# A change to a kernel

A Trainium2 kernel in raw Bass. Each change is traced through the code before it is run; then its result is given, and at the end why.

## The inputs

From the reference program:

~~~python
D_MODEL = 1024
BATCH = 1
SEQ = 512
DEPTH = 1
EPS = 1e-6
NEG = -1e30
A_HEADS = 8
A_KV_HEADS = 2
A_HEAD_DIM = 64
WINDOW = 128
BLOCK = 128
N_BUCKETS = 32
MAX_DISTANCE = 128
B_HEADS = 8
Q_LORA = 384
KV_LORA = 256
NOPE_DIM = 64
ROPE_DIM = 32
V_DIM = 64
ROPE_THETA = 10000.0
A_WIDTH = A_HEADS * A_HEAD_DIM
B_WIDTH = B_HEADS * V_DIM
MIX_WIDTH = A_WIDTH + B_WIDTH
IN_SPLITS = (A_WIDTH, A_KV_HEADS * A_HEAD_DIM, A_KV_HEADS * A_HEAD_DIM, Q_LORA, KV_LORA, ROPE_DIM)
IN_WIDTH = sum(IN_SPLITS)
N_EXPERTS = 16
EXPERT_FF = 1024
CAPACITY_FACTOR = 2
GRID_W = 64
CTX_LEN = 256
N_MIXERS = 2
A_HEADS_2 = 4
A_DK = 128
A_DV = 256
N_DIR = 2
CHUNK = 64
D_FF = 2816
A_PROJ = 2 * A_HEADS_2 * A_DK + A_HEADS_2 * A_DV + D_MODEL + 2 * N_DIR * A_HEADS_2
N_A = sum(1 for i in range(DEPTH) if i % N_MIXERS == 0)
N_B = DEPTH - N_A
_drawn_inputs = setup_inputs
def setup_inputs(seed=0):
    out = dict(first_inputs(seed))
    for name, value in second_inputs(seed + 1).items():
        if name != "x":
            out[name + "_2"] = value
    return out
def setup_inputs(seed=0):
    import zlib
    import numpy as np
    out = dict(_drawn_inputs(seed))
    spreads = {}
    factors = {'a_sink': 8.0,
     'b_mod_2': 3.183,
     'g_mix_2': 3.853,
     'g_ffn_2': 5.35,
     'a_head_gain_2': 8.0,
     'f_b_conv_2': 8.0}
    for name, (base, spread) in spreads.items():
        noise = np.random.default_rng([zlib.crc32(name.encode()), seed]).standard_normal(out[name].shape)
        drawn = base * np.exp(spread * noise) if base else spread * noise
        out[name] = __import__('jax').numpy.asarray(drawn.astype(out[name].dtype))
    for name, factor in factors.items():
        out[name] = (out[name] * factor).astype(out[name].dtype)
    return out
~~~

## The kernel

This version passes the check below. Parts that the changes do not touch are left out, as marked.

~~~python
from contextlib import ExitStack
import math
import numpy as np
# ... lines 4 to 9 stand in the diff
P = 128
S = 512
D = 1024
NT = S // P
KD = D // P
HALF = 512
AH, AKV, AD = 8, 2, 64
CQ, CKV, ROPE, NOPE, VD = 384, 256, 32, 64, 64
BH, BW = 8, 96
# ... lines 19 to 21 left out
NEXP, CAP, PAIRS = 16, 64, 8
# ... lines 23 to 26 left out
CTXN = 256
NCT = CTXN // P
ALLN = CTXN + S
FF = 2816
NF = FF // P
GRID = 64
# ... lines 33 to 36 left out
XR = 24576
PERS = 28672
T16 = 33280
Z = 37376
QKV = 43136
SPARE = 51328
WORDS = 53190
SHARED = {
# ... lines 45 to 49 left out
    "pe_mlstm": "pe_cb pe_Ms pe_Mt pe_Mo pe_ga pe_yT pe_w2",
    "pe_ffn": "pe_hF pe_up pe_dn",
    "act_stats": "ssq1 rs1s zsq st_s sqB st2s sqO rO2 ssq2 rs2s ssq3 rs3s rsMs ssq4 rs4s ssq5 rs5s",
    "act_front": "csil xT_a z_a zc qT_a kz",
    "act_window": "Ae Aes ptA_a oTa modrow",
    "act_latent": "qb_a kv_a kr_ready qh Be ptB oTb",
# ... lines 56 to 62 stand in the diff
    "dve_window": "As negA esA0 Aden Arec Ap ptA_d",
    "dve_latent": "qb_d kv_d kr0 krr_t krr k_ready qrr_t q_ready mc gcols kh negB Brec Bp",
# ... lines 65 to 71 stand in the diff
    def __init__(self, nc, ctx, known):
        self.nc, self.ctx, self.known = nc, ctx, known
        self.sems, self.count, self.here = {}, {}, {}
    def sem(self, name):
        name = SEM_OF.get(name, name)
        if name not in self.sems:
            self.sems[name] = self.ctx.enter_context(self.nc.semaphore(name))
        return self.sems[name]
    def inc(self, name, key=0, by=1):
        shared = SEM_OF.get(name, name)
        self.count[shared] = self.count.get(shared, 0) + by
        self.here[name, key] = self.count[shared]
        return self.sem(name), by
    def at(self, name, key=0):
        return self.sem(name), self.value(name, key)
    def value(self, name, key):
        assert not self.known or (name, key) in self.known, (name, key)
# ... lines 89 to 94 left out
    def loop(self, i, name, key=0):
        n = self.per_pass(name)
        return self.sem(name), i * n + (n + self.value(name, key))
    def before(self, i, name, key=0):
        return self.sem(name), i * self.per_pass(name) + self.value(name, key)
# ... lines 100 to 103 left out
def constants():
    ident = np.eye(P, dtype=np.float32)
    slot = np.tile(np.arange(CAP, dtype=np.float32), (P, 1))
# ... lines 107 to 115 left out
    bucket = np.where(rel > 0, 16, 0) + np.where(n < 8, n, np.minimum(large, 15))
    inside = n <= 128
    hot = np.zeros((P, S), np.float32)
    hot[bucket[inside], np.nonzero(inside)[0]] = 1.0
    outside = np.tile(np.where(inside, 0.0, NEG).astype(np.float32), (P, 1))
    return np.ascontiguousarray(np.concatenate([ident, slot, slotc, *rot], axis=1)), \
        np.ascontiguousarray(np.concatenate([hot, outside], axis=1))
C_LN1, C_CQ, C_CKV, C_OA, C_OB, C_GMIX, C_GFFN, C_BMOD, C_C, C_CC = 0, 8, 11, 13, 17, 21, 29, 37, 85, 93
C_CONV, C_BCONV, C_HG, C_AQ, C_AK, C_BQN, C_BKN, C_BG = 0, 66, 88, 96, 97, 98, 99, 100
def program(nc, I, out, known):
    bvec_dram = nc.dram_tensor("bias_rows_dram", (AH, P, S), F32, kind="Internal").ap()
    ctx = ExitStack()
# ... lines 128 to 134 stand in the diff
            v = SB[:, off:off + n]
            if len(shape) == 2:
                return v.rearrange("p (a b) -> p a b", a=shape[0])
# ... lines 138 to 143 stand in the diff
        def small(*shape):
            v = sb(where[0], *shape)
            where[0] += int(np.prod(shape))
            return v
        ident, slot_row, slot_col, cosT, sinT = small(P), small(CAP), small(1), small(4, 16), small(4, 16)
        vrow = small(2, P)
        COL_AT = where[0]
        col1, col2 = small(P), small(P)
# ... lines 152 to 157 left out
        ssq, rs = small(16), small(16)
# ... lines 159 to 162 left out
        mc = small(2, 48)
        gs1, gs2, gsc = small(8), small(8), small(8)
        wr = small(KD, 16)
        wg = small(KD, 16)
        sm4 = small(8)
        aff = small(NT, 16)
        posT = small(NT, 16)
        tmp64 = small(NT, 16)
# ... lines 171 to 177 stand in the diff
        w_qb = sb(W_QB, 3, 768)
        w_kvb = sb(W_KVB, 2, 1024)
        w_o = sb(W_O, KD, D)
        w_mod = sb(0, 3, 3072)
        x_res = sb(XR, NT, D)
        xT = sb(T16, KD, S)
        junk = sb(QKV + 7168, D)
        zsq = sb(XR, NT, QKW)
        zqk = sb(Z, NT, QKW)
        zr = sb(Z + NT * QKW, NT, ZR)
        cqT = sb(Z, 5, S)
        qTa = sb(QKV, 4, S)
        kz = sb(QKV + 2048, 4, S)
        bias = sb(QKV + 4096, AH, 384)
# ... lines 192 to 210 left out
        pos_row = sb(QKV + 7168, 2, S)
        sel, posr = pos_row[0:16, 0, :], pos_row[0:16, 1, :]
        ring = sb(RING, RINGN, 2, D)
        xeT = sb(T16, KD, P)
        onehot = sb(T16 + 1024, NT, P)
        GT = sb(T16 + 1536, S)
        posb = sb(T16 + 2048, S)
        ye = sb(T16 + 2560, D)
        sil = sb(QKV, 2, S)
        act = sb(QKV + 1024, 2, S)
        actT = sb(QKV + 2048, 2, 4, P)
        big = sb(0, 3, KD, HALF)
        vm = sb(12288, 6, D)
# ... lines 224 to 230 stand in the diff
        Mn = sb(QKV + 6912, 2, S)
        gates = sb(Z, 5, ALLN)
        osig = sb(Z, NT, D)
        xs = sb(T16, NT, D)
        ym = sb(T16, NT, D)
        cb = [sb(Z + 4096, 2, ALLN), sb(SPARE, 2, ALLN)]
        dw = sb(QKV, 6, ALLN)
        ptM = sb(QKV + 4608, 2, ALLN)
        negM, floor = (v.rearrange("p (n d h) -> p n d h", n=NT, d=2) for v in (negA, sumA))
        rM, dM = mxA, sm4
        hF = sb(QKV + 4096, KD, S)
        bmrow = sb(QKV + 4096, 2, D)
        PERS_cols = SB[:, COL_AT:COL_AT + 2 * P]
# ... lines 244 to 256 stand in the diff
        @block.tensor
        def _(pe):
            owner = {}
            turn = [0]
            def claim(b, *freed_by):
# ... lines 262 to 265 left out
            def nb(key, *freed_by, banks=8):
                b = turn[0] % banks
                turn[0] += 1
                bank_of[key] = claim(b, *freed_by)
                return b
            pe.wait_ge(*at("const_in"))
            pe.wait_ge(*at("vec_in", "last"))
# ... lines 273 to 288 left out
            for half in range(2):
                for k in range(KD):
                    if half == 0:
                        pe.wait_ge(*at("xT_" + "da"[k % 2], k))
# ... lines 293 to 302 left out
            for j in range(10):
                freed = ("qT_" + "da"[j % 2], j) if j < 4 else ("kz", 3) if j == 4 else ("cT", j - 5)
                b = nb(("T", j), freed)
                for t in range(NT):
# ... lines 307 to 310 left out
                    src = zqk[:, t, j * P:(j + 1) * P] if j < 5 else zr[:, t, (j - 4) * P:(j - 3) * P]
# ... lines 312 to 319 left out
            def a_scores(b):
                n, g = divmod(b, 2)
                lo, hi = keys(n)
                for i in range(4):
                    h = 4 * g + i
                    x = nb(("As", b, i), ("As", (b, i)), banks=5)
                    pe.matmul(bank(x, (hi - lo + 1) * P), qTa[:, h // 2, n * P:(n + 1) * P],
                              kz[:, 2 * g + h % 2, lo * P:(hi + 1) * P], start=True, stop=True).then_inc(*inc("pe_As", (b, i)))
# ... lines 328 to 342 left out
            for b in range(8):
                n, g = divmod(b, 2)
                lo, hi = keys(n)
# ... lines 346 to 455 left out
            for name, src, need in (("lgT", posr, "lg"), ("posT", posr, "pos")):
                x = nb(name, ("lgm" if name == "lgT" else name, 0))
                if name == "posT":
                    x2 = nb("affT", ("affT", 0))
# ... lines 460 to 572 left out
            for hf in range(2):
                pe.wait_ge(*at(f"big{(2 + hf) % 3}", 2 + hf))
                for tt in range(6):
                    x = nb(("v", hf, tt), ("v_" + "da"[tt % 2], (hf, tt)))
                    for k in range(KD):
                        src = hcT[:, k, tt * P:(tt + 1) * P] if tt < 2 else hT[:, k, (tt - 2) * P:(tt - 1) * P]
# ... lines 579 to 581 left out
            pe.wait_ge(*at("Mn", "last"))
# ... lines 583 to 586 left out
            for hf in range(2):
                pe.wait_ge(*at(f"big{(4 + hf) % 3}", 4 + hf))
# ... lines 589 to 617 left out
            pe.wait_ge(*at("cn", "last"))
# ... lines 619 to 641 left out
            for n in range(4):
                r, j = divmod((4, 5, 10, 11)[n], 4)
                x = nb(("ga", n), ("ga", n))
                pe.matmul(bank(x), ident[:, 32 * j:32 * j + 1].broadcast_to([P, P]), modrow[:, r, :], start=True, stop=True).then_inc(*inc("pe_ga", n))
            for k in range(KD):
                x = nb(("yT", k), ("yT_" + "da"[k % 2], k))
                for t in range(NT):
                    pe.wait_ge(*at("yn", t))
                    tr = pe.transpose(bank(x)[:, t * P:(t + 1) * P], ym[:, t, k * P:(k + 1) * P], ident)
                tr.then_inc(*inc("pe_yT", k))
            for hf in range(2):
                pe.wait_ge(*at(f"big{(6 + hf) % 3}", 6 + hf))
                for t in range(NT):
                    x = nb(("w2", hf, t), ("x2", (hf, t)))
                    for k in range(KD):
                        pe.wait_ge(*at("yT_" + "da"[k % 2], k))
# ... lines 658 to 690 stand in the diff
            def copy(o, i_, scale=1.0, bias=0.0):
                return act_(o, i_, ACT.Identity, bias=bias, scale=scale)
            eng.wait_ge(*at("csil0"))
            eng.wait_ge(*at("cols"))
            for v in range(2):
                a = act_(csil[:, :, v], col1[:, C_C + 8 * v:C_C + 8 * v + 8], ACT.Silu)
            a.then_inc(*inc("csil"))
            for t in range(NT):
# ... lines 699 to 701 left out
                act_(junk, x_res[:, t, :], ACT.Square, accum_out=ssq[:, t:t + 1]).then_inc(*inc("ssq1", t))
            for k in range(1, KD, 2):
                eng.wait_ge(*at("pe_xT", k))
                copy(xT[:, k, :], bank(k), scale=col1[:, C_LN1 + k:C_LN1 + k + 1]).then_inc(*inc("xT_a", k))
            eng.wait_ge(*at("rs1e"))
            act_(rs[:, 0:4], rs[:, 0:4], ACT.Sqrt).then_inc(*inc("rs1s"))
            eng.wait_ge(*at("rs1"))
            for t in range(NT):
# ... lines 710 to 712 left out
                copy(zr[:, t, 0:2 * ZCH - QKW], b[:, QKW - ZCH:ZCH], scale=rs[:, t:t + 1]).then_inc(*inc("z_a", (t, 1)))
            for t in range(NT):
# ... lines 715 to 720 left out
                act_(junk[:, 640:672], zr[:, t, 768:800], ACT.Square, scale=ROPE ** -0.5,
                     accum_out=st[:, t, 12:13]).then_inc(*inc("zsq", t))
# ... lines 723 to 725 left out
            for t in range(NT):
                copy(zr[:, t, 128:512], zr[:, t, 128:512], scale=st[:, t, 10:11])
                copy(zr[:, t, 512:768], zr[:, t, 512:768], scale=st[:, t, 11:12]).then_inc(*inc("zc", t))
            eng.wait_ge(*at("qcols"))
            for j in (1, 3):
                eng.wait_ge(*at("pe_T", j))
                copy(qTa[:, j, :], bank(bank_of["T", j]), scale=qcolA).then_inc(*inc("qT_a", j))
            eng.wait_ge(*at("pe_T", 4))
            eng.wait_ge(*at("kz0"))
            for n in range(4):
                g, e = divmod(n, 2)
                copy(kz[64 * e:64 * e + 64, n, :], bank(bank_of["T", 4])[64 * g:64 * g + 64, :],
                     scale=col2[64 * g:64 * g + 64, C_AK:C_AK + 1]).then_inc(*inc("kz", n))
            def a_exp(b):
                eng.wait_ge(*at("negA", b))
                for i in range(4):
                    x = 4 * b + i
                    t_ = pA[:, 4 * (b % 2) + i, 0:a_width(b)]
                    act_(t_, t_, ACT.Exp, bias=negA[:, x:x + 1], accum_out=sumA[:, x:x + 1]).then_inc(*inc("Ae", (b, i)))
# ... lines 745 to 747 left out
            for b in range(8):
# ... lines 749 to 752 left out
                for i in (1, 3):
# ... lines 754 to 756 left out
                    copy(ptA[:, i, 0:w], bank(bank_of["At", b, i], w)).then_inc(*inc("ptA_a", (b, i)))
# ... lines 758 to 760 left out
            for r in range(3):
                eng.wait_ge(*at("pe_mod", 15))
                copy(modrow[:, r, :], bank(5 + r)).then_inc(*inc("modrow", r))
            for t in range(NT):
                eng.wait_ge(*at("pe_qb", (t, 0)))
                copy(qb[:, t, 0:384], bank(bank_of["qb", t, 0], 384)).then_inc(*inc("qb_a", t))
                eng.wait_ge(*at("pe_kv", (t, 0)))
                src = bank(bank_of["kv", t, 0]).rearrange("p (h w) -> p h w", w=P)
# ... lines 769 to 785 left out
            def b_q(h):
# ... lines 787 to 789 left out
                copy(qkh[0:BW, 2 * (h % 2), :], PS[0:BW, bank_of["bT", h, 0] * HALF:(bank_of["bT", h, 0] + 1) * HALF],
                     scale=qcolB[0:BW, :]).then_inc(*inc("qh", h))
            def b_exp(u):
# ... lines 793 to 795 left out
                act_(pB[:, u % 3, :], bank(bank_of["Bs", u]), ACT.Exp, bias=negB[:, u:u + 1],
                     accum_out=sumB[:, u:u + 1]).then_inc(*inc("Be", u))
# ... lines 798 to 874 left out
            for k in range(1, KD, 2):
                eng.wait_ge(*at("pe_hcT", k))
                copy(hcT[:, k, :], bank(bank_of["hcT", k], CTXN), scale=gsc[:, k:k + 1], bias=mc[:, 1, k:k + 1]).then_inc(*inc("hcT_a", k))
            eng.wait_ge(*at("gabs"))
            act_(gates[0:36, 2, :], gates[0:36, 2, :], ACT.Exp, scale=-1.0).then_inc(*inc("gexp"))
            eng.wait_ge(*at("gexp"))
            act_(gates[0:36, 2, :], gates[0:36, 2, :], ACT.Ln, bias=1.0).then_inc(*inc("gln"))
            for h in range(MH):
                eng.wait_ge(*at("pe_kl", h))
                copy(kTm[:, h, CTXN:ALLN], bank(bank_of["kl", h]), scale=MDK ** -0.5).then_inc(*inc("kl", h))
                eng.wait_ge(*at("pe_kc", h))
                copy(kTm[:, h, 0:CTXN], bank(bank_of["kc", h], CTXN), scale=MDK ** -0.5).then_inc(*inc("kc", h))
            for hf in range(2):
                for tt in (1, 3, 5):
                    eng.wait_ge(*at("pe_v", (hf, tt)))
                    copy(vm[:, tt, hf * HALF:(hf + 1) * HALF], bank(bank_of["v", hf, tt])).then_inc(*inc("v_a", (hf, tt)))
# ... lines 891 to 895 left out
            eng.wait_ge(*at("cn", "last"))
            for hf in range(2):
                for t in range(NT):
                    eng.wait_ge(*at("pe_o", (hf, t)))
                    act_(osig[:, t, hf * HALF:(hf + 1) * HALF], bank(bank_of["o", hf, t]), ACT.Sigmoid).then_inc(*inc("osig", (hf, t)))
            def m_cb(h):
                for d in range(2):
                    eng.wait_ge(*at("pe_cb", (h, d)))
                    copy(cb[h % 2][:, d, :], PS[:, 6 * HALF + 256:8 * HALF]).then_inc(*inc("cb", (h, d)))
            def m_decay(u):
# ... lines 906 to 911 left out
                L, lo = CTXN + (n + 1) * P, CTXN + n * P
# ... lines 913 to 918 left out
                act_(f[:, lo:L], f[:, lo:L], ACT.Exp, bias=negM[:, n, 0, h:h + 1]).then_inc(*inc("Df", u))
                eng.wait_ge(*at("Dbm", u))
                act_(b[:, lo:L], b[:, lo:L], ACT.Exp, bias=negM[:, n, 1, h:h + 1]).then_inc(*inc("Db", u))
            def m_y(u):
# ... lines 923 to 928 left out
                copy(ym[:, n, h * MDV:(h + 1) * MDV], b).then_inc(*inc("ym", u))
# ... lines 930 to 932 left out
            for u in range(16):
# ... lines 934 to 938 left out
                L, lo = CTXN + (n + 1) * P, CTXN + n * P
                if n < 3:
                    copy(m_[:, L:ALLN], b[:, L:ALLN], scale=rM[:, 2 * u + 1:2 * u + 2])
                copy(m_[:, 0:L], f[:, 0:L], scale=rM[:, 2 * u:2 * u + 1]).then_inc(*inc("Mp_a", u))
# ... lines 943 to 945 left out
                copy(ptM[:, u % 2, 0:384], bank(4, 384)).then_inc(*inc("ptM_a", u))
# ... lines 947 to 950 left out
            m_y(15)
            eng.wait_ge(*at("rsMe"))
            act_(rs, rs, ACT.Sqrt).then_inc(*inc("rsMs"))
            for k in range(1, KD, 2):
                eng.wait_ge(*at("pe_yT", k))
# ... lines 956 to 978 stand in the diff
        @block.vector
        def _(eng):
            ve = nc.vector
            def mean_eps(o, i_, n):
                return ve.tensor_scalar(o, i_, 1.0 / n, EPS, ALU.mult, ALU.add)
# ... lines 984 to 989 left out
            ve.tensor_tensor(bvec[0:AH, :], PS[0:AH, HALF:2 * HALF], outside[0:AH, :], ALU.add).then_inc(*inc("bvec"))
# ... lines 991 to 1004 left out
            mean_eps(rs[:, 0:4], ssq[:, 0:4], D).then_inc(*inc("rs1e"))
            eng.wait_ge(*at("rs1s"))
            ve.reciprocal(rs[:, 0:4], rs[:, 0:4]).then_inc(*inc("rs1"))
            eng.wait_ge(*at("rs1"))
            for t in range(NT):
                eng.wait_ge(*at("pe_z", (t, 0)))
                ve.tensor_scalar(zqk[:, t, 0:ZCH], bank(bank_of["z", t, 0], ZCH), rs[:, t:t + 1], None, ALU.mult).then_inc(*inc("z_d", (t, 0)))
                eng.wait_ge(*at("pe_z", (t, 2)))
                ve.tensor_scalar(zr[:, t, 2 * ZCH - QKW:ZR], bank(bank_of["z", t, 2], ZCH), rs[:, t:t + 1], None, ALU.mult).then_inc(*inc("z_d", (t, 2)))
# ... lines 1014 to 1018 left out
            ve.tensor_scalar(st, st, EPS, None, ALU.add).then_inc(*inc("st_e"))
# ... lines 1020 to 1033 left out
            def a_soft1(b):
                n, g = divmod(b, 2)
                lo = max(0, n - 1) - (n - 1)
# ... lines 1037 to 1049 left out
                ve.tensor_tensor(esA[:, x], sink[:, 4 * g:4 * g + 4], negA[:, x], ALU.add).then_inc(*inc("esA0", b))
# ... lines 1051 to 1070 left out
            for t in range(NT):
# ... lines 1072 to 1074 left out
                src = bank(bank_of["kv", t, 1]).rearrange("p (h w) -> p h w", w=P)
# ... lines 1076 to 1115 left out
            for r in range(3):
                eng.wait_ge(*at("pe_mc", r))
                src = bank(bank_of["mc", r]).rearrange("p (q j w) -> p j q w", q=4, j=4)
# ... lines 1119 to 1256 left out
            for name, lo, n in (("gl", CTXN, S), ("gc", 0, CTXN)):
                eng.wait_ge(*at("pe_" + name))
                x = bank_of[name] * HALF
                for q in range(4):
                    d = q % 2
                    src = PS[32 * q:32 * q + 4, x:x + n]
                    dst = gates[32 * d:32 * d + 4, q // 2, lo:lo + n]
# ... lines 1264 to 1273 left out
            ve.tensor_tensor(CC, IT, BC, ALU.subtract).then_inc(*inc("cc"))
            eng.wait_ge(*at("cc"))
            ve.tensor_tensor_scan(TM, CC, CC, 0.0, ALU.max, ALU.max).then_inc(*inc("mm"))
            ve.tensor_copy(cn[0:36, :], CC)
            eng.wait_ge(*at("mm"))
            ve.tensor_tensor(BC, BC, TM, ALU.add).then_inc(*inc("bm"))
# ... lines 1280 to 1283 left out
            ve.tensor_copy(Mn[32:36, 1, :], gates[32:36, 3, CTXN:ALLN][:, ::-1]).then_inc(*inc("Mn", "last"))
            ve.tensor_copy(cn[32:36, 0:CTXN], gates[32:36, 4, 0:CTXN][:, ::-1])
            ve.tensor_copy(cn[32:36, CTXN:ALLN], gates[32:36, 4, CTXN:ALLN][:, ::-1]).then_inc(*inc("cn", "last"))
# ... lines 1287 to 1298 left out
            def m_weights(u):
# ... lines 1300 to 1303 left out
                L, lo = CTXN + (n + 1) * P, CTXN + n * P
# ... lines 1305 to 1309 left out
                ve.tensor_tensor_reduce(w_[:, lo:ALLN], w_[:, lo:ALLN], s_[:, lo:ALLN], 1.0, 0.0, ALU.mult, ALU.add, dM[:, 2:3]).then_inc(*inc("Mw", u))
                eng.wait_ge(*at("Mw", u))
                ve.tensor_tensor(dM[:, 1:2], dM[:, 1:2], dM[:, 2:3], ALU.add).then_inc(*inc("Mw1", u))
# ... lines 1313 to 1320 left out
            for u in range(16):
                n = u % 4
                w_, m_ = dw[:, 3 * (u % 2) + 1, :], dw[:, 3 * (u % 2) + 2, :]
                lo = CTXN + n * P
# ... lines 1325 to 1328 left out
                ve.scalar_tensor_tensor(m_[:, lo:lo + P], w_[:, lo:lo + P], r, m_[:, lo:lo + P], ALU.mult, ALU.add).then_inc(*inc("Mp_d", u))
# ... lines 1330 to 1336 left out
            ve.tensor_scalar(rs, ssq, EPS, None, ALU.add).then_inc(*inc("rsMe"))
            eng.wait_ge(*at("rsMs"))
            ve.reciprocal(rs, rs).then_inc(*inc("rsM"))
            eng.wait_ge(*at("rsM"))
            for t in range(NT):
                for h in range(MH):
                    v = ym[:, t, h * MDV:(h + 1) * MDV]
                    a = ve.scalar_tensor_tensor(v, v, rs[:, 4 * t + h:4 * t + h + 1], osig[:, t, h * MDV:(h + 1) * MDV], ALU.mult, ALU.mult)
                a.then_inc(*inc("yn", t))
            eng.wait_ge(*at("bmod_in"))
            for n in range(4):
                eng.wait_ge(*at("pe_ga", n))
                g, c = n // 2, slice((n % 2) * HALF, (n % 2 + 1) * HALF)
                ve.tensor_tensor(ga_b[:, g, c], bank(bank_of["ga", n]), bmrow[:, g, c], ALU.add).then_inc(*inc("ga", n))
# ... lines 1351 to 1363 stand in the diff
                mean_eps(rs[:, c], ssq[:, c], D).then_inc(*inc(name + "e", name_key[0]))
                eng.wait_ge(*at(name + "s", name_key[0]))
                ve.reciprocal(rs[:, c], rs[:, c]).then_inc(*inc(name, name_key[0]))
                eng.wait_ge(*at(name, name_key[0]))
            name_key = [0]
            last = {}
            eng.wait_ge(*at("ga", 3))
# ... lines 1371 to 1403 stand in the diff
            eng.wait_ge(*at("vrow0"))
            v1, v2 = vrow[:, 0, :], vrow[:, 1, :]
            def rows(dst, r, name, n):
                eng.dma_start(dst[r:r + n, :], I[name].rearrange("a (r c) -> (a r) c", c=P)).then_inc(*inc("vec_in", "last", 16))
            rows(v1, C_LN1, "ln1_g", 8)
# ... lines 1409 to 1416 left out
            eng.dma_start(v1[C_CC:C_CC + 8, :], I["c_ctx_2"].rearrange("(r c) -> r c", c=P)).then_inc(*inc("vec_in", "last", 16))
            eng.dma_start(v2[C_CONV:C_CONV + 66, :], I["f_w_conv_2"].rearrange("a k (r c) -> (a k r) c", c=P)).then_inc(*inc("vec_in", "last", 16))
            rows(v2, C_BCONV, "f_b_conv_2", NF)
            rows(v2, C_HG, "a_head_gain_2", 8)
            for r, name in ((C_AQ, "a_q_norm_g"), (C_AK, "a_k_norm_g")):
                for e in range(2):
                    eng.dma_start(v2[r:r + 1, 64 * e:64 * e + 64], I[name]).then_inc(*inc("vec_in", "last", 16))
            eng.dma_start(v2[C_BQN:C_BQN + 1, 0:64], I["b_qn_g"]).then_inc(*inc("vec_in", "last", 16))
            eng.dma_start(v2[C_BKN:C_BKN + 1, 0:64], I["b_kn_g"]).then_inc(*inc("vec_in", "last", 16))
            for q in range(4):
                eng.dma_start(v2[C_BG:C_BG + 1, 32 * q:32 * q + 4], I["a_b_gate_2"][:, 4 * q:4 * q + 4]).then_inc(*inc("vec_in", "last", 16))
            eng.dma_start(gq.rearrange("p a b -> p (a b)"), I["b_qr_g"].broadcast_to([P, ROPE])).then_inc(*inc("rope_in", 0, 16))
            eng.dma_start(gk.rearrange("p a b -> p (a b)"), I["b_kr_g"].broadcast_to([P, ROPE])).then_inc(*inc("rope_in", 0, 16))
            eng.dma_start(sink, I["a_sink"].broadcast_to([P, AH])).then_inc(*inc("rope_in", 0, 16))
            eng.memset(kz, 0.0).then_inc(*inc("kz0"))
            for u in range(16):
                h, n = divmod(u, 4)
                lo = CTXN + n * P
                if u >= 2:
                    eng.wait_ge(*at("pe_Mt", u - 2))
                for j, name, cm in ((0, "Df", 1), (1, "Db", -1)):
                    v = dw[:, 3 * (u % 2) + j, lo:lo + P]
                    if n == 0:
# ... lines 1440 to 1445 stand in the diff
            xv = I["x"].rearrange("a (t p) d -> p (a t) d", p=P)
            for t in range(NT):
                sp.dma_start(x_res[:, t, :], xv[:, t, :]).then_inc(*inc(f"x_in{t}", 0, 16))
            sp.dma_start(modrow[:, 0:2, :].rearrange("p a b -> p (a b)"), I["const_b"]).then_inc(*inc("hot_in", 0, 16))
            sp.dma_start(relb[0:32, :], I["rel_bias"]).then_inc(*inc("relb_in", 0, 16))
            wv = I["w_in"].rearrange("a (k p) n -> p (a k) n", p=P)
# ... lines 1452 to 1454 left out
            sp.dma_start(bvec_dram, bvec[0:AH, :].unsqueeze(1).broadcast_to([AH, P, S])).then_inc(*inc("bvec_out", 0, 16))
            sp.wait_ge(*at("bvec_out"))
            sp.dma_start(bias, bass.AP(bvec_dram.tensor, P - 1, [[S - 1, P], [P * S, AH], [1, 384]])).then_inc(*inc("bias_in", 0, 16))
            sp.dma_start(w_qb, I["w_qb"].rearrange("a (k p) n -> p (a k) n", p=P)).then_inc(*inc("w_qb", 0, 16))
            sp.dma_start(w_kvb, I["w_kvb"].rearrange("a (k p) n -> p (a k) n", p=P)).then_inc(*inc("w_kvb", 0, 16))
            sp.dma_start(w_o, I["w_o"].rearrange("a (k p) n -> p (a k) n", p=P)).then_inc(*inc("w_o", 0, 16))
            sp.dma_start(wr, I["w_router"].rearrange("a (k p) n -> p (a k) n", p=P)).then_inc(*inc("wr_in", 0, 16))
# ... lines 1462 to 1467 left out
            gate = [I[n].rearrange("a e (c j p) f -> (a e) c p j f", p=P, j=2) for n in ("w_gate", "w_up", "w_down")]
            def expert_load(pair, c):
                kind, e = EXPERT_ORDER[c // 4]
                src = gate["guy".index(kind)]
# ... lines 1472 to 1480 left out
            sp.dma_start(x_res, xv).then_inc(*inc("x_again", 0, 16))
            sp.dma_start(g2row, I["ln2_g"].broadcast_to([P, D])).then_inc(*inc("g2_in", 0, 16))
# ... lines 1483 to 1494 left out
            sp.wait_ge(*M.end("x_pe_sc"))
            sp.dma_start(wg, I["a_w_in_2"].rearrange("a (k p) n -> p (a k) n", p=P)[:, :, 3072:3088]).then_inc(*inc("wg_in", 0, 16))
            sp.dma_start(xc, I["ctx_2"].rearrange("a (t p) d -> p (a t) d", p=P)).then_inc(*inc("xc_in", 0, 16))
            aw = I["a_w_in_2"].rearrange("a (k p) n -> p (a k) n", p=P)
            ow = I["a_w_out_2"].rearrange("a (k p) n -> p (a k) n", p=P)
# ... lines 1500 to 1509 stand in the diff
                    lo = (512, 0, 1024, 1536, 2048, 2560)[n]
# ... lines 1511 to 1520 stand in the diff
            sp.wait_ge(*at("pe_Mo", 15))
            sp.wait_ge(*at("Mp_d", 15))
            bm = I["b_mod_2"]
# ... lines 1524 to 1548 stand in the diff
                sp.dma_start(ov[:, t, :], x_res[:, t, :]).then_inc(*inc("out", 0, 16))
            sp.wait_ge(*at("out"))
        return M.result()
_INS = ["x", "rel_bias", "ln1_g", "w_in", "a_q_norm_g", "a_k_norm_g", "a_sink", "cq_norm_g", "w_qb", "ckv_norm_g",
        "w_kvb", "b_qn_g", "b_qr_g", "b_kn_g", "b_kr_g", "out_a_g", "out_b_g", "w_o", "ln2_g", "w_router", "w_gate",
        "w_up", "w_down", "c_2", "ctx_2", "c_ctx_2", "w_mod_2", "b_mod_2", "g_mix_2", "g_ffn_2", "a_w_in_2",
        "a_b_gate_2", "a_head_gain_2", "a_w_out_2", "f_w_up_2", "f_w_conv_2", "f_b_conv_2", "f_w_down_2", "g_final_2"]
# ... lines 1556 to 1568 left out
~~~

## The check

Each version is built for the chip and then run in the instruction-level simulator with its race detector on. The run must end, and the outputs must be finite and agree with the reference within bounds. A version can fail by a data race, a semaphore race, a deadlock, NaN or inf, wrong values, a read of memory that it has not written, or a refusal by the build. The simulator fills memory that was never written with NaN and refuses most reads of bytes that still belong to an earlier tile.

## Change 1, to the kernel above

~~~diff
--- before.py
+++ after.py
@@ -4,6 +4,7 @@
 import concourse.bass as bass
 from concourse import mybir
 F32 = mybir.dt.float32
+F32R = mybir.dt.float32r
 ALU = mybir.AluOpType
 ACT = mybir.ActivationFunctionType
 AX = mybir.AxisListType
@@ -56,7 +57,8 @@
     "act_router": "h2T_a lg lge affT",
     "act_proj": "hT_a hcT_a gexp gln kl kc v_a floor osig",
     "act_mlstm": "cb Df Db Mp_a ptM_a ym yT_a",
-    "act_ffn": "hF_a cv1 cs",
+    "act_ffn": "cv1 cs gh whi hh",
+    "pool_ffn": "gl_lo",
     "dve_stats": "rs1e rs1 st st_e st_r st2r st2e st2i rO1 rO3 rs2e rs2 rs3e rs3 rsMe rsM rs4e rs4 rs5e rs5",
     "dve_setup": "csil0 ones cols bvec qcols",
     "dve_front": "xT_d z_d zqk qT_d cT",
@@ -65,7 +67,7 @@
     "dve_router": "oTn x1 h2 h2T_d lgx lgm lgs lgr aff topk sel slots pos0 pos posT",
     "dve_proj": "xs xc g0 hT_d hcT_d gl gc gabs lf bc cc mm bm Mn cn ql v_d mcol",
     "dve_mlstm": "Mw Mw1 Mw3 Mw2 Mr Mp_d ptM_d yn ga yT_d x2m x2",
-    "dve_ffn": "xf hF_d cv0 cv gT x3m x3 fin",
+    "dve_ffn": "xf hF_d cv0 cv gm x3m x3 fin wlo hl",
 }
 SEM_OF = {step: name for name, steps in SHARED.items() for step in steps.split()}
 class Marks:
@@ -128,7 +130,16 @@
     with ctx:
         M = Marks(nc, ctx, known)
         inc, at = M.inc, M.at
+        base = -(-nc.sbuf_base // 32) * 32
         SB = ctx.enter_context(nc.sbuf_tensor("sb", [P, WORDS], F32))
+        def place(name, off, n, dtype):
+            return nc.alloc_sbuf_tensor_at(name, [P, n], dtype, offset=base + 4 * off)
+        R_LOW = place("r_low", 0, 12288, F32R)
+        R_MID = place("r_mid", 12288, 12288, F32R)
+        R_TOP = place("r_top", T16, 9728, F32R)
+        R_ACT = place("r_act", QKV + 3072, 5120, F32R)
+        RAW = place("raw", 0, 12288, F32)
+        CONV = place("conv", SPARE, 3 * S, F32)
         PS = ctx.enter_context(nc.psum_tensor("ps", [P, 8 * HALF], F32))
         def sb(off, *shape):
             n = int(np.prod(shape))
@@ -138,6 +149,8 @@
             if len(shape) == 3:
                 return v.rearrange("p (a b c) -> p a b c", a=shape[0], b=shape[1])
             return v
+        def view(v, *shape):
+            return v.rearrange("p (a b) -> p a b", a=shape[0])
         def bank(b, n=HALF):
             return PS[:, b * HALF:b * HALF + n]
         where = [PERS]
@@ -171,7 +184,10 @@
         max8 = small(2, 8)
         selcur = small(P)
         relb = small(AH)
+        where[0] += -where[0] % 8
+        MODROW = where[0]
         modrow = small(3, HALF)
+        R_MOD = place("r_mod", MODROW, 3 * HALF, F32R)
         assert where[0] <= T16, where[0] - T16
         hot, outside, bvec = modrow[:, 0, :], modrow[:, 1, :], modrow[:, 2, :]
         w_in = sb(W_IN, KD, 1440)
@@ -224,7 +240,6 @@
         kTm = sb(18432, MH, ALLN)
         qTm = sb(21504, MH, S)
         xc = sb(21504, NCT, D)
-        gT = sb(12288, NF, S)
         hT = sb(QKV, KD, S)
         hcT = sb(QKV + 4096, KD, CTXN)
         cn = sb(QKV + 6144, ALLN)
@@ -244,13 +259,29 @@
         yT = sb(12288, KD, S)
         ga_b = sb(QKV, 2, D)
         gfin = sb(QKV + 2048, D)
-        conv = sb(SPARE, 3, S)
+        conv = view(CONV[:, :], 3, S)
         def a_width(b):
             return (2 if b // 2 in (0, NT - 1) else 3) * P
-        DOWN = [(0, 5, Z), (5, 4, T16), (9, 1, 23552), (10, 1, QKV + 3072), (11, 4, 4096), (15, 4, 8192), (19, 3, 0)]
-        def w_down_at(f):
-            f0, n, off = next(w for w in DOWN if w[0] <= f < w[0] + w[1])
-            return SB[:, off + (f - f0) * D:off + (f - f0 + 1) * D]
+        GROUP = 12
+        PIECES = [("up", j) for j in range(6)] + [("down", j) for j in range(3)] \
+            + [("up", j) for j in range(6, NF // 2)] + [("down", j) for j in range(3, 6)]
+        def w_raw(q, o=0, n=4096):
+            return RAW[:, (8 + q) % 3 * 4096 + o:(8 + q) % 3 * 4096 + o + n]
+        def w_lo(q, o=0, n=4096):
+            return R_LOW[:, (8 + q) % 3 * 4096 + o:(8 + q) % 3 * 4096 + o + n]
+        def w_hi(q, o=0, n=4096):
+            at_ = (Z - T16, 0)[q % 2] + o
+            return R_TOP[:, at_:at_ + n]
+        def piece_end(q):
+            kind, j = PIECES[q]
+            return ("pe_up", (2 * j + 1, 1)) if kind == "up" else ("pe_dn", (j, 3, 1))
+        hF_hi = [R_ACT[:, D + k * S:D + (k + 1) * S] for k in range(KD)]
+        hF_lo = [R_ACT[:, k * S:(k + 1) * S] for k in range(2)] \
+            + [R_TOP[:, 8192 + k * S:8192 + (k + 1) * S] for k in range(3)] + [R_MOD[:, k * S:(k + 1) * S] for k in range(3)]
+        def g_hi(f):
+            return R_MID[:, (f % GROUP) * 2 * S:(f % GROUP) * 2 * S + S]
+        def g_lo(f):
+            return R_MID[:, (f % GROUP) * 2 * S + S:(f % GROUP + 1) * 2 * S]
         block = ctx.enter_context(nc.Block())
         bank_of = {}
         EXPERT_ORDER = [("g", 0), ("u", 0), ("g", 1), ("u", 1), ("y", 0), ("y", 1)]
@@ -658,33 +689,52 @@
                         mm = pe.matmul(bank(x), yT[:, k, t * P:(t + 1) * P], big[:, (6 + hf) % 3, k, :], start=(k == 0), stop=(k == KD - 1))
                     mm.then_inc(*inc("pe_w2", (hf, t)))
             for k in range(KD):
-                x = nb(("hF", k), ("hF_" + "da"[k % 2], k))
+                x = nb(("hF", k), ("hF_d", k))
                 for t in range(NT):
                     pe.wait_ge(*at("xf", t))
                     tr = pe.transpose(bank(x)[:, t * P:(t + 1) * P], xs[:, t, k * P:(k + 1) * P], ident)
                 tr.then_inc(*inc("pe_hF", k))
-            for f in range(NF):
-                slot = (8 + f // 2) % 3
-                if f % 2 == 0:
-                    pe.wait_ge(*at(f"big{slot}", 8 + f // 2))
-                for j, freed in enumerate(("cv", "gT")):
-                    x = nb((("gate", "val")[j], f), (freed, f))
-                    for k in range(KD):
-                        if f == 0:
-                            pe.wait_ge(*at("hF_" + "da"[k % 2], k))
-                        mm = pe.matmul(bank(x), big[:, slot, k, 256 * j + (f % 2) * P:256 * j + (f % 2 + 1) * P], hF[:, k, :],
-                                       start=(k == 0), stop=(k == KD - 1))
-                    mm.then_inc(*inc("pe_up", (f, j)))
-            for t in range(NT):
+            def split_product(o, a_hi, a_lo, b_hi, b_lo, first, last):
+                pe.matmul(o, a_hi, b_hi, start=first, stop=False)
+                pe.matmul(o, a_hi, b_lo, start=False, stop=False)
+                return pe.matmul(o, a_lo, b_hi, start=False, stop=last)
+            def down(q, t):
+                j = PIECES[q][1]
+                hi, lo = view(w_hi(q), 4), view(w_lo(q), 4)
                 for hf in range(2):
-                    x = nb(("dn", t, hf), ("x3", (t, hf)))
-                    for f in range(NF):
+                    if j in (0, 3):
+                        nb(("dn", j // 3, t, hf), ("x3", (j // 3, t, hf)))
+                    x = bank_of["dn", j // 3, t, hf]
+                    fs = range(4 * j, min(4 * j + 4, NF))
+                    for f in fs:
                         if t == 0 and hf == 0:
-                            pe.wait_ge(*at("gT", f))
-                            pe.wait_ge(*at(f"w_down{next(g for g, w in enumerate(DOWN) if w[0] <= f < w[0] + w[1])}"))
-                        mm = pe.matmul(bank(x), gT[:, f, t * P:(t + 1) * P], w_down_at(f)[:, hf * HALF:(hf + 1) * HALF],
-                                       start=(f == 0), stop=(f == NF - 1))
-                    mm.then_inc(*inc("pe_dn", (t, hf)))
+                            pe.wait_ge(*at("gl_lo", f))
+                        mm = split_product(bank(x), g_hi(f)[:, t * P:(t + 1) * P], g_lo(f)[:, t * P:(t + 1) * P],
+                                           hi[:, f % 4, hf * HALF:(hf + 1) * HALF], lo[:, f % 4, hf * HALF:(hf + 1) * HALF],
+                                           f == GROUP * (j // 3), f in (GROUP - 1, NF - 1))
+                    mm.then_inc(*inc("pe_dn", (j, t, hf)))
+            for q, (kind, j) in enumerate(PIECES):
+                if (kind, j) == ("down", 5):
+                    continue
+                pe.wait_ge(*at("wlo", (q, 1)))
+                if kind == "up":
+                    hi, lo = view(w_hi(q), KD), view(w_lo(q), KD)
+                    for f in (2 * j, 2 * j + 1):
+                        for i, freed in enumerate(("cv", "gm")):
+                            x = nb((("gate", "val")[i], f), (freed, f))
+                            c = slice(256 * i + (f % 2) * P, 256 * i + (f % 2 + 1) * P)
+                            for k in range(KD):
+                                if f == 0 and i == 0:
+                                    pe.wait_ge(*at("hl", k))
+                                mm = split_product(bank(x), hi[:, k, c], lo[:, k, c], hF_hi[k], hF_lo[k], k == 0, k == KD - 1)
+                            mm.then_inc(*inc("pe_up", (f, i)))
+                else:
+                    for t in range(NT):
+                        down(q, t)
+                        if j == 4:
+                            if t == 0:
+                                pe.wait_ge(*at("wlo", (q + 1, 0)))
+                            down(q + 1, t)
         @block.scalar
         def _(eng):
             act_ = nc.scalar.activation
@@ -956,23 +1006,46 @@
                 copy(yT[:, k, :], bank(bank_of["yT", k]), scale=col2[:, C_HG + k:C_HG + k + 1]).then_inc(*inc("yT_a", k))
             for t in range(NT):
                 eng.wait_ge(*at("x2", (1, t)))
-                act_(osig[:, 0, :], x_res[:, t, :], ACT.Square, accum_out=ssq[:, t:t + 1]).then_inc(*inc("ssq4", t))
+                act_(sb(QKV + 6144, D), x_res[:, t, :], ACT.Square, accum_out=ssq[:, t:t + 1]).then_inc(*inc("ssq4", t))
                 eng.wait_ge(*at("rs4e", t))
                 act_(rs[:, t:t + 1], rs[:, t:t + 1], ACT.Sqrt).then_inc(*inc("rs4s", t))
-            for k in range(1, KD, 2):
-                eng.wait_ge(*at("pe_hF", k))
-                copy(hF[:, k, :], bank(bank_of["hF", k]), scale=gs2[:, k:k + 1], bias=mc[:, 0, 24 + k:25 + k]).then_inc(*inc("hF_a", k))
-            for f in range(NF):
-                if f >= 3:
-                    eng.wait_ge(*at("gT", f - 3))
-                eng.wait_ge(*at("pe_up", (f, 0)))
-                copy(conv[:, f % 3, :], bank(bank_of["gate", f]), scale=col2[:, C_CONV + NF + f:C_CONV + NF + f + 1],
-                     bias=col2[:, C_BCONV + f:C_BCONV + f + 1]).then_inc(*inc("cv1", f))
-                eng.wait_ge(*at("cv", f))
-                act_(conv[:, f % 3, :], conv[:, f % 3, :], ACT.Silu).then_inc(*inc("cs", f))
-            for t in range(NT):
-                eng.wait_ge(*at("x3", (t, 1)))
-                act_(hF[:, 0:2, :].rearrange("p a b -> p (a b)"), x_res[:, t, :], ACT.Square,
+            def round_piece(q):
+                n = 8 + q
+                eng.wait_ge(*at(f"big{n % 3}", n))
+                if q >= 2:
+                    eng.wait_ge(*at(*piece_end(q - 2)))
+                for half in range(2):
+                    if PIECES[q] == ("down", 5) and half:
+                        continue
+                    o = half * 2048
+                    copy(w_hi(q, o, 2048), w_raw(q, o, 2048)).then_inc(*inc("whi", (q, half)))
+            eng.wait_ge(*at("yn", 3))
+            round_piece(0)
+            for k in range(KD):
+                eng.wait_ge(*at("hF_d", k))
+                copy(hF_hi[k], conv[:, k % 3, :]).then_inc(*inc("hh", k))
+            for q, (kind, j) in enumerate(PIECES):
+                if q + 1 < len(PIECES):
+                    if q == 0:
+                        eng.wait_ge(*at("pe_hF", KD - 1))
+                    round_piece(q + 1)
+                for f in (2 * j, 2 * j + 1) if kind == "up" else ():
+                    if f == GROUP:
+                        eng.wait_ge(*at("x3", (0, 3, 1)))
+                    if f >= 3:
+                        eng.wait_ge(*at("gl_lo", f - 3))
+                    else:
+                        eng.wait_ge(*at("hl", KD - 1))
+                    eng.wait_ge(*at("pe_up", (f, 0)))
+                    copy(conv[:, f % 3, :], bank(bank_of["gate", f]), scale=col2[:, C_CONV + NF + f:C_CONV + NF + f + 1],
+                         bias=col2[:, C_BCONV + f:C_BCONV + f + 1]).then_inc(*inc("cv1", f))
+                    eng.wait_ge(*at("cv", f))
+                    act_(conv[:, f % 3, :], conv[:, f % 3, :], ACT.Silu).then_inc(*inc("cs", f))
+                    eng.wait_ge(*at("gm", f))
+                    copy(g_hi(f), conv[:, f % 3, :]).then_inc(*inc("gh", f))
+            for t in range(NT):
+                eng.wait_ge(*at("x3", (1, t, 1)))
+                act_(sb(QKV + 6144, D), x_res[:, t, :], ACT.Square,
                      accum_out=ssq[:, 8 + t:9 + t]).then_inc(*inc("ssq5", t))
                 eng.wait_ge(*at("rs5e", t))
                 act_(rs[:, 8 + t:9 + t], rs[:, 8 + t:9 + t], ACT.Sqrt).then_inc(*inc("rs5s", t))
@@ -1351,13 +1424,13 @@
             for k in range(0, KD, 2):
                 eng.wait_ge(*at("pe_yT", k))
                 ve.tensor_scalar(yT[:, k, :], bank(bank_of["yT", k]), col2[:, C_HG + k:C_HG + k + 1], None, ALU.mult).then_inc(*inc("yT_d", k))
-            def gated_add(src, g, t, hf, name):
+            def gated_add(src, g, t, hf, name, key):
                 if (name, hf) in last:
                     eng.wait_ge(*at(*last[name, hf]))
-                last[name, hf] = (name, (t, hf)) if name == "x3" else (name, (hf, t))
+                last[name, hf] = (name, key)
                 c = slice(hf * HALF, (hf + 1) * HALF)
-                ve.tensor_tensor(conv[:, hf, :], src, ga_b[:, g, c], ALU.mult).then_inc(*inc(name + "m", (t, hf)))
-                eng.wait_ge(*at(name + "m", (t, hf)))
+                ve.tensor_tensor(conv[:, hf, :], src, ga_b[:, g, c], ALU.mult).then_inc(*inc(name + "m", key))
+                eng.wait_ge(*at(name + "m", key))
                 return ve.tensor_tensor(x_res[:, t, c], x_res[:, t, c], conv[:, hf, :], ALU.add)
             def row_scale(name, c):
                 eng.wait_ge(*at("ssq" + name[2], name_key[0]))
@@ -1371,33 +1444,56 @@
             for hf in range(2):
                 for t in range(NT):
                     eng.wait_ge(*at("pe_w2", (hf, t)))
-                    gated_add(bank(bank_of["w2", hf, t]), 0, t, hf, "x2").then_inc(*inc("x2", (hf, t)))
+                    gated_add(bank(bank_of["w2", hf, t]), 0, t, hf, "x2", (hf, t)).then_inc(*inc("x2", (hf, t)))
                     if hf == 1:
                         name_key[0] = t
                         row_scale("rs4", slice(t, t + 1))
                         ve.tensor_scalar(xs[:, t, :], x_res[:, t, :], rs[:, t:t + 1], None, ALU.mult).then_inc(*inc("xf", t))
-            for k in range(0, KD, 2):
-                eng.wait_ge(*at("pe_hF", k))
-                ve.tensor_scalar(hF[:, k, :], bank(bank_of["hF", k]), gs2[:, k:k + 1], mc[:, 0, 24 + k:25 + k], ALU.mult, ALU.add).then_inc(*inc("hF_d", k))
-            for f in range(NF):
-                g, c = bank(bank_of["gate", f]), conv[:, f % 3, :]
-                eng.wait_ge(*at("cv1", f))
-                ve.scalar_tensor_tensor(c[:, GRID:S], g[:, 0:S - GRID], col2[:, C_CONV + f:C_CONV + f + 1], c[:, GRID:S],
-                                        ALU.mult, ALU.add).then_inc(*inc("cv0", f))
-                eng.wait_ge(*at("cv0", f))
-                ve.scalar_tensor_tensor(c[:, 0:S - GRID], g[:, GRID:S], col2[:, C_CONV + 2 * NF + f:C_CONV + 2 * NF + f + 1],
-                                        c[:, 0:S - GRID], ALU.mult, ALU.add).then_inc(*inc("cv", f))
-                eng.wait_ge(*at("cs", f))
-                eng.wait_ge(*at("pe_up", (f, 1)))
-                ve.tensor_tensor(gT[:, f, :], c, bank(bank_of["val", f]), ALU.mult).then_inc(*inc("gT", f))
-            eng.wait_ge(*at("gfin_in"))
-            for t in range(NT):
-                for hf in range(2):
-                    eng.wait_ge(*at("pe_dn", (t, hf)))
-                    gated_add(bank(bank_of["dn", t, hf]), 1, t, hf, "x3").then_inc(*inc("x3", (t, hf)))
-                name_key[0] = t
-                row_scale("rs5", slice(8 + t, 9 + t))
-                ve.scalar_tensor_tensor(x_res[:, t, :], x_res[:, t, :], rs[:, 8 + t:9 + t], gfin, ALU.mult, ALU.mult).then_inc(*inc("fin", t))
+            def rest_of_piece(q):
+                for half in range(2):
+                    if PIECES[q] == ("down", 5) and half:
+                        continue
+                    o = half * 2048
+                    eng.wait_ge(*at("whi", (q, half)))
+                    ve.tensor_tensor(w_lo(q, o, 2048), w_raw(q, o, 2048), w_hi(q, o, 2048).bitcast(F32), ALU.subtract).then_inc(*inc("wlo", (q, half)))
+            rest_of_piece(0)
+            eng.wait_ge(*at("x2", (1, 3)))
+            for k in range(KD + 1):
+                if k < KD:
+                    eng.wait_ge(*at("pe_hF", k))
+                    if k >= 3:
+                        eng.wait_ge(*at("hl", k - 3))
+                    ve.tensor_scalar(conv[:, k % 3, :], bank(bank_of["hF", k]), gs2[:, k:k + 1], mc[:, 0, 24 + k:25 + k],
+                                     ALU.mult, ALU.add).then_inc(*inc("hF_d", k))
+                if k:
+                    eng.wait_ge(*at("hh", k - 1))
+                    ve.tensor_tensor(hF_lo[k - 1], conv[:, (k - 1) % 3, :], hF_hi[k - 1].bitcast(F32), ALU.subtract).then_inc(*inc("hl", k - 1))
+            for q, (kind, j) in enumerate(PIECES):
+                if q + 1 < len(PIECES):
+                    rest_of_piece(q + 1)
+                for f in (2 * j, 2 * j + 1) if kind == "up" else ():
+                    g, c = bank(bank_of["gate", f]), conv[:, f % 3, :]
+                    eng.wait_ge(*at("cv1", f))
+                    ve.scalar_tensor_tensor(c[:, GRID:S], g[:, 0:S - GRID], col2[:, C_CONV + f:C_CONV + f + 1], c[:, GRID:S],
+                                            ALU.mult, ALU.add).then_inc(*inc("cv0", f))
+                    eng.wait_ge(*at("cv0", f))
+                    ve.scalar_tensor_tensor(c[:, 0:S - GRID], g[:, GRID:S], col2[:, C_CONV + 2 * NF + f:C_CONV + 2 * NF + f + 1],
+                                            c[:, 0:S - GRID], ALU.mult, ALU.add).then_inc(*inc("cv", f))
+                    eng.wait_ge(*at("cs", f))
+                    eng.wait_ge(*at("pe_up", (f, 1)))
+                    ve.tensor_tensor(c, c, bank(bank_of["val", f]), ALU.mult).then_inc(*inc("gm", f))
+                if (kind, j) in (("down", 2), ("down", 5)):
+                    group = j // 3
+                    if group:
+                        eng.wait_ge(*at("gfin_in"))
+                    for t in range(NT):
+                        for hf in range(2):
+                            eng.wait_ge(*at("pe_dn", (j, t, hf)))
+                            gated_add(bank(bank_of["dn", group, t, hf]), 1, t, hf, "x3", (group, t, hf)).then_inc(*inc("x3", (group, t, hf)))
+                        if group:
+                            name_key[0] = t
+                            row_scale("rs5", slice(8 + t, 9 + t))
+                            ve.scalar_tensor_tensor(x_res[:, t, :], x_res[:, t, :], rs[:, 8 + t:9 + t], gfin, ALU.mult, ALU.mult).then_inc(*inc("fin", t))
         @block.gpsimd
         def _(eng):
             eng.memset(vrow.rearrange("p a b -> p (a b)"), 1.0).then_inc(*inc("vrow0"))
@@ -1440,6 +1536,9 @@
                         eng.wait_ge(*at("cb", (h, j)))
                     eng.affine_select(out=v, in_=cb[h % 2][:, j, lo:lo + P], compare_op=ALU.is_ge, fill=NEG, base=0,
                                       pattern=[[-cm, P]], channel_multiplier=cm).then_inc(*inc(name + "m", u))
+            for f in range(NF):
+                eng.wait_ge(*at("gh", f))
+                eng.tensor_tensor(g_lo(f), conv[:, f % 3, :], g_hi(f).bitcast(F32), ALU.subtract).then_inc(*inc("gl_lo", f))
         @block.sync
         def _(sp):
             sp.dma_start(SB[:, PERS:PERS + P + CAP + 1 + 128], I["const_a"]).then_inc(*inc("const_in", 0, 16))
@@ -1500,10 +1599,10 @@
             uw = I["f_w_up_2"].rearrange("a (k p) n -> p (a k) n", p=P)
             freed = {3: ("pe_kc", 3), 4: ("pe_ql", 3), 5: ("pe_v", (0, 5)), 6: ("pe_v", (1, 5)), 7: ("pe_o", (0, 3)),
                      8: ("pe_o", (1, 3)), 9: ("pe_w2", (0, 3)), 10: ("pe_w2", (1, 3))}
-            for n in range(11, 19):
-                freed[n] = ("pe_up", (2 * (n - 11) + 1, 1))
+            for q in range(3, len(PIECES)):
+                freed[8 + q] = piece_end(q - 3)
             def piece(n):
-                dst = big[:, n % 3, :, :]
+                dst = big[:, n % 3, :, :] if n < 8 else view(w_raw(n - 8), KD)
                 if n in freed:
                     sp.wait_ge(*at(*freed[n]))
                 if n < 6:
@@ -1511,10 +1610,15 @@
                     sp.dma_start(dst, aw[:, :, lo:lo + HALF]).then_inc(*inc(f"big{n % 3}", n, 16))
                 elif n < 8:
                     sp.dma_start(dst, ow[:, :, (n - 6) * HALF:(n - 5) * HALF]).then_inc(*inc(f"big{n % 3}", n, 16))
-                else:
-                    lo = (n - 8) * 256
+                elif PIECES[n - 8][0] == "up":
+                    lo = PIECES[n - 8][1] * 256
                     sp.dma_start(dst[:, :, 0:256], uw[:, :, lo:lo + 256]).then_inc(*inc(f"big{n % 3}", n, 16))
                     sp.dma_start(dst[:, :, 256:512], uw[:, :, FF + lo:FF + lo + 256]).then_inc(*inc(f"big{n % 3}", n, 16))
+                else:
+                    f0 = 4 * PIECES[n - 8][1]
+                    nf = min(4, NF - f0)
+                    sp.dma_start(view(w_raw(n - 8), 4)[:, 0:nf, :], dwn[:, f0:f0 + nf, :]).then_inc(*inc(f"big{n % 3}", n, 16))
+            dwn = I["f_w_down_2"].rearrange("a (f p) n -> p (a f) n", p=P)
             for n in range(9):
                 piece(n)
             sp.wait_ge(*at("pe_Mt", 15))
@@ -1524,25 +1628,8 @@
             for g in range(2):
                 sp.dma_start(bmrow[:, g, :], bm[:, (2 + 3 * g) * D:(3 + 3 * g) * D].broadcast_to([P, D])).then_inc(*inc("bmod_in", 0, 16))
             sp.dma_start(gfin, I["g_final_2"].rearrange("(a n) -> a n", a=1).broadcast_to([P, D])).then_inc(*inc("gfin_in", 0, 16))
-            piece(9)
-            piece(10)
-            dwn = I["f_w_down_2"].rearrange("a (f p) n -> p (a f) n", p=P)
-            def down(g):
-                f0, n, off = DOWN[g]
-                sp.dma_start(sb(off, n, D), dwn[:, f0:f0 + n, :]).then_inc(*inc(f"w_down{g}", 0, 16))
-            sp.wait_ge(*at("ga", 3))
-            down(3)
-            sp.wait_ge(*at("pe_hF", 7))
-            sp.wait_ge(*at("ssq4", 3))
-            for g in (0, 1):
-                down(g)
-            sp.wait_ge(*at("x2", (1, 3)))
-            down(2)
-            for n in range(11, 19):
+            for n in range(9, 8 + len(PIECES)):
                 piece(n)
-            for g, f in ((4, 17), (5, 19), (6, 21)):
-                sp.wait_ge(*at("pe_up", (f, 1)))
-                down(g)
             ov = out.rearrange("a (t p) d -> p (a t) d", p=P)
             for t in range(NT):
                 sp.wait_ge(*at("fin", t))
~~~

### Trace

1. Hunks in order.
   - `F32R` is added.
   - Semaphore groups: `hF_a` and `gT` go. `gh whi hh`, `gm wlo hl` and a new `pool_ffn` (`gl_lo`) come.
   - `place` makes alias tensors: R_LOW and RAW over words 0..12288, R_MID 12288..24576, R_TOP 33280..43008, R_ACT 46208..51328, CONV 51328..52864.
   - `modrow` is padded to 8 words and aliased by R_MOD.
   - The DOWN table is replaced by 17 PIECES and the hi/lo views.
   - TensorE uses three-matmul products. Down runs in two groups of f (0..11, 12..21).
   - ScalarE rounds pieces, VectorE forms remainders, GpSimd forms `g_lo`.
   - SP loads pieces 9..24.

2. Do the new regions overlap live data?
   - `w_hi` even is 37376..41472, which is `osig`; `w_hi` odd is 33280..37376, which is `xs`.
   - `hF_lo` 2..4 is 41472..43008, formerly `cb[0]`; `hF_lo` 0..1 is 46208..47232.
   - `hF_hi` is 47232..51328.
   - `ga_b` and `gfin` end at QKV+3072 = 46208, exactly where R_ACT starts.
   - `x_res` starts at 24576, where R_MID ends.
   - `osig` is last read at `yn`, and `eng.wait_ge(*at("yn", 3))` precedes `round_piece(0)`.
   - `xs` is last read by the transposes; `eng.wait_ge(*at("pe_hF", KD - 1))` precedes `round_piece(1)`.
   - `modrow` is read by the `pe_ga` matmuls. VectorE waited `ga` 3 before it writes R_MOD.
   - The alias base rounds `nc.sbuf_base` to 32 bytes. Whether `sb` starts there is decided by the allocator, which is not printed. All offsets used (0, 12288, 33280, 46208, 51328 and MODROW) are multiples of 8 words.

3. The Square scratch moved to QKV+6144 = 49280..50304. `bmrow` ends at 49280, so there is no overlap. It covers `hF_hi` 4 and 5, written later by the same engine after `hF_d`, which follows `pe_hF`, `xf` and `ssq4`. At the end, `x3 (1,t,1)` comes after the last `pe_dn`, so TensorE has finished with `hF_hi`.

4. Raw slots. Piece q uses slot (8+q)%3: q=0 slot 2, q=1 slot 0, q=2 slot 1, q=3 slot 2.
   - Loads 9 and 10 wait `pe_w2 (0,3)` and `(1,3)`, the readers of big pieces 6 (slot 0) and 7 (slot 1).
   - Load q=3 waits `piece_end(0)` = `pe_up (1,1)`. TensorE reached that after `wlo (0,1)`, so ScalarE and VectorE had also read the raw data.
   - q=16 goes to slot 0 and waits `piece_end(13)` = `pe_up (21,1)`.
   - An up piece adds 32 to its DMA semaphore and a down piece 16; each wait takes the value recorded after the last increment for its key. Successive loads on one slot are separated by that chain, so no increments mix.

5. `w_lo` overwrites raw in place: `w_lo = raw - w_hi` has the same element positions. VectorE with two fp32 tensor inputs has no 2-port mode, as the Trainium skill states for `tensor_tensor`, so reads stay ahead of writes. `w_hi(q)` reuses `w_hi(q-2)`; `if q >= 2: eng.wait_ge(*at(*piece_end(q - 2)))` covers TensorE, and TensorE's own `wlo` wait covers VectorE's read. q=16 writes only 2048 words, matching rows 20 and 21 loaded by `nf = min(4, 2)`. Its second half is skipped by both engines, and `down` reads only `f % 4` = 0 and 1. No unwritten word is read.

6. The conv ring. At hF, k=0,1,2 fill slots 0,1,2; k=3 waits `hl 0`. The earlier `x2m` use of slots 0 and 1 closes with `x2 (1,3)`. At f=0..2 ScalarE waits `hl 7`; at f=3 it waits `gl_lo 0`, the last reader (GpSimd) of slot 0. Within one f the order is cv1, cv0, cv, cs, gm, gh, gl_lo, each waiting on the one before. After f=11, `x3m` writes slots 0 and 1. VectorE first waits `pe_dn (2,0,0)`, and TensorE waited `gl_lo` 11 in piece 8. At f=12 ScalarE waits `x3 (0,3,1)`, so slots 0 and 1 are free again.

7. g ring: f=12 reuses f=0's words. Does TensorE still read them? The same `x3 (0,3,1)` follows `pe_dn (2,3,1)`, after every group 0 matmul. GpSimd's `g_lo(12)` follows `gh 12`. The ring words up to 16384 held `yT`; its readers, the w2 products, ended before `x2`.

8. PSUM banks. Each up f takes two banks, so gate f reuses the bank freed by `cv` of f-4 and val by `gm`. Down 0 takes eight `nb` calls, one per (t, hf), and pieces 1 and 2 keep accumulating in those banks. `start` is true only at f=0 or f=12 on the first of three products, `stop` at 11 or 21. The Trainium skill says the first matmul clears the whole bank's bits; each bank holds one group, so nothing is lost. Up f=12 claims a bank owned by `("dn",0,0,0)`, freed by its `x3`. The body of `claim` is left out.

9. Deadlock? Start: ScalarE does the ssq4 loop, then `round_piece(0)`; VectorE finishes `xf`, then waits `whi (0,·)`, then hF. TensorE transposes need only `xf`. No cycle.
   - Middle, q=5: ScalarE rounds piece 6 after `piece_end(4)` = `pe_up (9,1)`, which needs frees only up to f=5, then serves f=10 and 11. VectorE follows the same order.
   - q=8: ScalarE rounds 9 after `piece_end(7)`, VectorE forms its remainder, then does x3. ScalarE's next round, 10, waits `pe_dn (2,3,1)`, which needs nothing from it.
   - End: TensorE in piece 15 at t=0 waits `wlo (16,0)`. ScalarE gives `whi (16,0)` after `pe_dn (3,3,1)` and VectorE subtracts before anything else that waits. Load 16 needs only `pe_up (21,1)`. TensorE skips piece 16 in its loop, having done it inside 15; `pe_dn (5,t,hf)` is what VectorE waits on. The chain ends.

10. Semaphore owners: `whi hh gh cv1 cs` all come from ScalarE, `gm wlo hl cv` from VectorE, `gl_lo` alone from GpSimd. No group mixes engines. Names in the SHARED lines that are left out cannot be compared.

11. Operands. Both sides of each new product are F32R, written by ScalarE, VectorE or GpSimd through F32R handles, so producers round on write. Each output is 512 columns, one bank. GpSimd touches SBUF only. The bitcast keeps width. The page on TensorE gives no separate rule for fp32r width here; no printed line shows a refusal.

12. Indices and values. Up raw is [8, 512], gate 0..255 and val 256..511; `c` = 256i + 128(f%2) selects them. Down raw is [4, 1024], `f % 4` by hf, and groups 4j..4j+3 match. The three terms omit only lo×lo, which is second order. Gated adds run once per group, summing to the full down product; `gfin` and the norm are applied only in group 1.

13. Padding adds at most 7 words before `assert where[0] <= T16`; the total cannot be formed.

14. No fault was found. The riskiest new access is the reuse of the g ring and conv slots at f=12, closed by `eng.wait_ge(*at("x3", (0, 3, 1)))`. What remains open is the alias base and the builder's view of F32R. The forecast is that the version passes.

Verdict before the run: it passes the check (chance of passing: 77 in 100).

### Result

The version passed the check.

## Why change 1 passed

A near version was refused by the build:

~~~text
AssertionError: SBUF tensor r_mod_55 offset=142844 not aligned to 32
  line 1652, in kernel: known = program(nc, aps, out, known)
  line 189, in program: R_MOD = place("r_mod", MODROW, 3 * HALF, F32R)
  line 136, in place: return nc.alloc_sbuf_tensor_at(name, [P, n], dtype, offset=base + 4 * off)
~~~

From that version to this one:

~~~diff
--- before.py
+++ after.py
@@ -185,4 +185,5 @@
         selcur = small(P)
         relb = small(AH)
+        where[0] += -where[0] % 8
         MODROW = where[0]
         modrow = small(3, HALF)
~~~

The rule comes from the message: a tensor placed with `alloc_sbuf_tensor_at` as here must start at a multiple of 32 bytes. `place` passes `offset=base + 4 * off`, and `base = -(-nc.sbuf_base // 32) * 32` makes the base a multiple of 32, so `off` must be a multiple of 8 words. The constant offsets are: 0, 12288, 33280, 46208 and 51328. R_MOD is the exception: MODROW comes from the running count `where[0]`, which sizes such as `small(1)` leave at any remainder.

The near version lacked only `where[0] += -where[0] % 8`. Its offset, 142844, is 32 × 4463 + 28, so MODROW stood 7 words past a multiple of 8, and the build refused `r_mod_55`. With the line, one word is added and the offset becomes 142848 = 32 × 4464. `modrow` and R_MOD both start after the padding, so they still name the same words, and `assert where[0] <= T16` still held. R_MOD is needed for `hF_lo` 5 to 7.

The reuse of conv slots and of the g ring at f=12 is a separate risk, kept in order by `eng.wait_ge(*at("x3", (0, 3, 1)))`; a run without that wait: not run.

On a chip. No chip run of this version is shown, and a pass in the simulator leaves that open.

The trace in hindsight. The forecast was right. One reason in step 3 was false, though its conclusion holds: `x3 (1,t,1)` follows only `pe_dn (5,t,1)`, so for t below 3 it can come before the last `pe_dn`; TensorE has finished with `hF_hi` because its last reads are the up products, which end at `pe_up (21,1)`, before the second group of down pieces. Step 2 decided the build risk: it noted the base rounded to 32 bytes and MODROW a multiple of 8 words, with step 13 bounding the padding at 7 words (one was needed). It did not say that the builder refuses a misaligned start, and step 14 named the f=12 reuse as riskiest instead. Recounted and sound: `hF_hi` 4 and 5 at 49280..50304, `piece_end(13)` = `pe_up (21,1)`, gate f on the bank of f-4. The pass settles, for build and simulator, the doubts left open on the alias base (step 2) and F32R operands (step 11). Steps 8 and 10 met left-out lines, the body of `claim` and other SHARED lines; the run showed no fault there.

To carry over. When a change places a second SBUF tensor over words handed out by a running counter, check that the start in bytes, base included, is a multiple of 32, and that any padding comes before both names take their offset.
